# A change to a kernel

A Trainium2 kernel in Tile for eight cores. Each change is traced through the code before it is run; then its result is given, and at the end why.

## The inputs

From the reference program:

~~~python
D_MODEL = 1024
BATCH = 1
SEQ = 2048
DEPTH = 1
SSM_WIDTH = 512
SSM_GROUP = 16
SSM_GROUPS = SSM_WIDTH // SSM_GROUP
SSM_STATE = 64
ATT_HEADS = 8
ATT_HEAD_DIM = 64
ATT_WIDTH = ATT_HEADS * ATT_HEAD_DIM
KV_LATENT = 128
IDX_HEADS = 4
IDX_HEAD_DIM = 64
TOPK_MAX = 256
Q_BLOCK = 128
FFN_HIDDEN = ((-(-8 * D_MODEL // 3) + 255) // 256) * 256
IN_SIZES = (SSM_WIDTH, ATT_WIDTH, KV_LATENT, IDX_HEADS * IDX_HEAD_DIM, IDX_HEAD_DIM, IDX_HEADS, D_MODEL, D_MODEL)
D_IN = sum(IN_SIZES)
EPS = 1e-6
kernel_name = "hybrid_s5_dsa_swiglu_adaln"
~~~

The reference program's inputs, by name, type and shape, before any split over the cores:

~~~text
x: bfloat16 [1, 2048, 1024]
c: bfloat16 [1, 1024]
w_mod: bfloat16 [1, 1024, 6144]
b_mod: bfloat16 [1, 6144]
norm1_g: bfloat16 [1, 1024]
w_in: bfloat16 [1, 1024, 3524]
ssm_a_re: bfloat16 [1, 32, 64]
ssm_a_im: bfloat16 [1, 32, 64]
ssm_log_dt: bfloat16 [1, 32]
ssm_b_re: bfloat16 [1, 32, 64, 16]
ssm_b_im: bfloat16 [1, 32, 64, 16]
ssm_c_re: bfloat16 [1, 32, 16, 64]
ssm_c_im: bfloat16 [1, 32, 16, 64]
ssm_d: bfloat16 [1, 512]
w_ssm_glu: bfloat16 [1, 512, 2048]
b_ssm_glu: bfloat16 [1, 2048]
kv_norm_g: bfloat16 [1, 128]
idx_k_norm_g: bfloat16 [1, 64]
w_uk: bfloat16 [1, 128, 8, 64]
w_uv: bfloat16 [1, 128, 8, 64]
w_attn_proj: bfloat16 [1, 512, 1024]
w_out: bfloat16 [1, 1024, 1024]
norm2_g: bfloat16 [1, 1024]
w_ffn_gate: bfloat16 [1, 1024, 2816]
w_ffn_up: bfloat16 [1, 1024, 2816]
w_ffn_down: bfloat16 [1, 2816, 1024]
final_g: bfloat16 [1024]
~~~

## The kernel

This version passes the check below. Parts that the changes do not touch are left out, as marked.

~~~python
import math
import numpy as np
import concourse.bass as bass
from concourse import mybir
from concourse.replica_groups import PhysicalAddress, get_dma_mask_from_physical, logical_to_physical_core_id
F32 = mybir.dt.float32
BF16 = mybir.dt.bfloat16
F16 = mybir.dt.float16
ACT = mybir.ActivationFunctionType
OP = mybir.AluOpType
AX = mybir.AxisListType
CORES = ("core_a", "core_b", "hbm")
# ... lines 13 to 16 left out
TWO_PI = 2.0 * math.pi
D, HID, TOPK = 1024, 2816, 256
C_XS, C_Q, C_IX, C_GA = 0, 512, 1024, 1476
# ... lines 20 to 37 left out
def kernel(tc, ins, outs):
    nc = tc.nc
    out = outs[0]
    vec, act, pool, pe, sp = nc.vector, nc.scalar, nc.gpsimd, nc.tensor, nc.sync
    import contextlib
    st = contextlib.ExitStack()
    with st:
        cst = st.enter_context(tc.sbuf_pool(name="cst", bufs=1))
        sml = st.enter_context(tc.sbuf_pool(name="sml", bufs=2))
        wk = st.enter_context(tc.sbuf_pool(name="wk", bufs=2))
        big = st.enter_context(tc.sbuf_pool(name="big", bufs=1))
        ring = st.enter_context(tc.sbuf_pool(name="ring", bufs=1))
        phase = contextlib.ExitStack()
        st.enter_context(phase)
        def newpool(name):
            phase.close()
            return phase.enter_context(tc.sbuf_pool(name=name, bufs=1, reuse_waits="tile"))
        er = newpool("er")
        ps = st.enter_context(tc.psum_pool(name="ps", bufs=4))
        pl = st.enter_context(tc.psum_pool(name="pl", bufs=2))
        def T(shape, dt, name, p=cst, **kw):
            return p.tile(list(shape), dt, name=name, **kw)
        def mmps(name="mm"):
            return ps.tile([128, 512], F32, name=name, tag="mm")
        def allgather(dst, src, stream=None):
            with tc.collective(replica_groups=GROUPS, shared_outs=[dst], sems=1, stream=stream) as cc:
                (r,) = cc.sems
                n = len(src.shape) - 1
                f = " ".join("abcd"[:n])
                inc = cc.remote_dma_broadcast_einops(dst, src, remote_sem=r, repeat=f"R p {f} -> S p R {f}")
                cc.wait_inc(r, inc, acquire=[dst])
# ... lines 69 to 73 left out
                cc.wait_inc(r, inc, acquire=[dst])
        ET = mybir.EngineType
        start = contextlib.ExitStack()
        start.enter_context(tc.manual_schedule(engines={ET.PE, ET.Activation, ET.DVE, ET.Pool, ET.SP}))
        crw = T([8, 128], BF16, "crw")
        sp.dma_start(crw[:], ins["c"][0].rearrange("(k p) -> k p", p=128))
        pid = sp.partition_id()
        lvals = nc.inline_tensor(np.repeat(np.arange(8, dtype=np.float32)[:, None], 128, 1).reshape(8, 128, 1))
        lval = T([128, 1], F32, "lval")
        sp.dma_start(lval[:], lvals[bass.ds(pid, 1)].rearrange("o p f -> (o p) f"))
        wmod = T([128, 8, 768], BF16, "wmod", er, tag="w0")
        wmv = ins["w_mod"][0].rearrange("(k p) n -> p k n", p=128)
        sp.dma_start(wmod[:, 0:4], wmv[:, 0:4])
        act.dma_start(wmod[:, 4:8], wmv[:, 4:8])
        x_sb = T([128, 2, D], BF16, "x_sb", big)
        xv = ins["x"][0].rearrange("(t j l) d -> l j t d", l=8, j=128)
        sp.dma_start(x_sb[:], xv[bass.ds(pid, 1)].rearrange("o j t d -> (o j) t d"))
        def wview(name, c0=None, c1=None):
            v = ins[name][0]
            if c0 is not None:
                v = v[:, c0:c1]
            return v.rearrange("(k p) n -> p k n", p=128)
        wix = T([128, 8, N_IX], BF16, "wix", er)
        idf = T([128, 128], F32, "idf")
        pool.memset(idf[:], 0.0)
        pool.affine_select(out=idf[:], in_=idf[:], compare_op=OP.not_equal, fill=1.0, base=0,
                           pattern=[[-1, 128]], channel_multiplier=1)
        mhalf = T([128, 8], F32, "mhalf")
        pool.memset(mhalf[:], -0.5)
        ddB = T([128, 8, 256], F32, "ddB", er)
        pool.iota(ddB[:], pattern=[[1, 8], [8, 256]], base=-1024, channel_multiplier=-8,
                  allow_small_or_imprecise_dtypes=True)
        rows = T([46, 128], BF16, "rows")
        pool.dma_start(rows[24:30, :], ins["b_mod"][0].rearrange("(k p) -> k p", p=128))
        pool.dma_start(rows[8:16, :], ins["norm1_g"][0].rearrange("(k p) -> k p", p=128))
        pool.dma_start(rows[16:24, :], ins["norm2_g"][0].rearrange("(k p) -> k p", p=128))
        pool.dma_start(rows[30:46, :], ins["b_ssm_glu"][0].rearrange("(k p) -> k p", p=128))
        pool.dma_start(rows[0:8, :], ins["final_g"].rearrange("(k p) -> k p", p=128))
        def bcast(ap_1d, n, name):
            t = T([128, n], BF16, name)
            pool.dma_start(t[:], ap_1d.unsqueeze(0).broadcast_to([128, n]))
            return t
        gc = bcast(ins["kv_norm_g"][0], 128, "gc")
        gk = bcast(ins["idx_k_norm_g"][0], 64, "gk")
        def pt_(name, shape=(128, 4), p=cst):
            return T(list(shape), F32, name, p)
        def ptt(o, a, b, op):
            pool.tensor_tensor(out=o, in0=a, in1=b, op=op)
        def pts(o, a, s1, s2, o1, o2=None):
            if o2 is None:
# ... lines 124 to 139 stand in the diff
            v = ins[name][0].rearrange("(g s) " + pat + " -> s g " + pat, s=8)
            return v[bass.ds(pid, 1)].rearrange("o g " + pat + " -> (o g) " + pat)
        rws = T([12, 128], BF16, "rws")
        crow = T([64, 2, 2, 64], BF16, "crow")
        br = T([128, 4, 16], BF16, "br")
        bi = T([128, 4, 16], BF16, "bi")
        ldt = T([128, 4], BF16, "ldt")
        ldv = ins["ssm_log_dt"][0].rearrange("(g s) -> s g", s=8)[bass.ds(pid, 1)]
        sp.dma_start(ldt[:], ldv.broadcast_to([128, 4]))
        dre = mine("ssm_a_re", "p").unsqueeze(1).broadcast_to([4, 2, 64])
        dim_ = mine("ssm_a_im", "p").unsqueeze(1).broadcast_to([4, 2, 64])
        sp.dma_start(rws[0:4, :].rearrange("g (h p) -> g h p", h=2), dre)
        sp.dma_start(rws[4:8, :].rearrange("g (h p) -> g h p", h=2), dim_)
        dv = ins["ssm_d"][0].rearrange("(g s c) -> s g c", s=8, c=16)[bass.ds(pid, 1)].rearrange("o g c -> (o g) c")
        sp.dma_start(rws[8:12, :].rearrange("g (l c) -> g l c", l=8), dv.unsqueeze(1).broadcast_to([4, 8, 16]))
        for h in range(2):
            for bt, nm in ((br, "ssm_b_re"), (bi, "ssm_b_im")):
                sp.dma_start(bt[64 * h:64 * h + 64], mine(nm, "p c").rearrange("g p c -> p g c"))
        for i, nm in enumerate(("ssm_c_re", "ssm_c_im")):
            for g in range(4):
                sp.dma_start(crow[16 * g:16 * g + 16, i, 0, :], mine(nm, "c p")[g])
        idb = T([128, 128], BF16, "idb")
        vec.tensor_copy(idb[:], idf[:])
        ones_f = T([128, 128], F32, "ones_f")
        vec.memset(ones_f[:], 1.0)
        idh = T([128, 128], F16, "idh")
        vec.tensor_copy(idh[:], idf[:])
        ones_h = T([128, 128], F16, "ones_h")
        vec.memset(ones_h[:], 1.0)
        def rsqrt_pool(dst, src, w):
            pool.tensor_tensor(out=dst, in0=src, in1=mhalf[:, 0:w], op=OP.pow)
        tp = ps.tile([128, 512], BF16, name="tp", tag="mm")
        pe.transpose(tp[:, 0:8], crw[:, :], idb[0:8, 0:8])
        condf = T([128, 8], F32, "condf")
        act.activation(condf[:], tp[:, 0:8], ACT.Silu)
        cond2 = T([128, 8, 2], BF16, "cond2")
        vec.tensor_copy(cond2[:, :, 0], condf[:])
        vec.tensor_tensor(out=cond2[:, :, 1], in0=condf[:], in1=cond2[:, :, 0], op=OP.subtract)
        accA = T([128, 8, 128], F32, "accA", big)
        accB = T([128, 8, 256], F32, "accB", big, tag="accB")
        lvA = T([128, 1], F32, "lvA")
        vec.tensor_scalar(lvA[:], lval[:], -1024.0, None, op0=OP.add)
        ddd = T([128, 8, 128], F32, "ddd", er)
        dd2 = T([128, 8, 256], F32, "dd2", er)
        act.activation(dd2[:], ddB[:], ACT.Copy, scale=-DELTA * ACC)
        for acc, n, lv in ((accA, 128, lvA), (accB, 256, lval)):
            vec.tensor_scalar(acc[:], ddB[:, :, 0:n], lv[:, 0:1], NEG_S * ACC, op0=OP.is_gt, op1=OP.mult)
            if n == 128:
                vec.tensor_scalar(ddd[:], ddB[:, :, 0:n], 1024.0, -DELTA * ACC, op0=OP.add, op1=OP.mult)
                vec.tensor_tensor(out=acc[:], in0=acc[:], in1=ddd[:], op=OP.add)
        pms = []
        for kh in range(2):
            pm = pl.tile([128, 1024], F32, name="pm", tag="pb")
# ... lines 193 to 197 left out
        tp2 = ps.tile([128, 512], BF16, name="tp2", tag="mm")
# ... lines 199 to 205 left out
        vec.tensor_tensor(out=m6[:, 1], in0=m6[:, 0], in1=pms[1], op=OP.add)
        vec.tensor_tensor(out=mod6[:], in0=m6[:, 1, :, 0], in1=pvec[:, 24:30], op=OP.add)
        vec.tensor_tensor(out=mod6[:], in0=mod6[:], in1=m6[:, 1, :, 1], op=OP.add)
        mod = T([128, 8, 6], F32, "mod")
        allgather(mod[:], mod6[:])
# ... lines 211 to 215 left out
        edges = (-7.5 * DELTA, 2048.5 * DELTA)
        nedge = T([128, 2], F32, "nedge")
        cut4, edge4 = T([128, 4], F32, "cut4"), T([128, 4], F32, "edge4")
        for e in range(2):
            vec.memset(edge4[:, 2 * e:2 * e + 2], edges[e])
            for t in range(2):
                vec.memset(cut4[:, 2 * e + t:2 * e + t + 1], cuts[t])
        for e in range(2):
            vec.memset(nedge[:, e:e + 1], -edges[e])
        ssv = T([128, 2], F32, "ssv")
        sq = [T([128, D], BF16, f"sq{t}", er) for t in range(2)]
        rs1 = T([128, 2], F32, "rs1")
        xn = T([128, 2, D], F32, "xn", er)
        for t in range(2):
            act.activation(sq[t][:], x_sb[:, t, :], ACT.Square, accum_out=ssv[:, t:t + 1])
            vec.tensor_scalar(ssv[:, t:t + 1], ssv[:, t:t + 1], 1.0 / D, EPS, op0=OP.mult, op1=OP.add)
            rsqrt_pool(rs1[:, t:t + 1], ssv[:, t:t + 1], 1)
            vec.tensor_scalar(xn[:, t, :], x_sb[:, t, :], rs1[:, t:t + 1], None, op0=OP.mult)
        dtv = T([128, 4], F32, "dtv")
        act.activation(dtv[:], ldt[:], ACT.Exp)
        def wtile(name, shape, view, after=None, eng=vec):
            t = T(shape, BF16, name, ring, tag="w", bufs=RING)
            if after is not None:
                eng.tensor_copy(t[:, 0, 0:1], after)
            sp.dma_start(t[:], view)
            return t
        modf = mod[:].rearrange("p r i -> p (r i)")
        shift1, scale1, gate1 = modf[:, 0:8], modf[:, 8:16], modf[:, 16:24]
        shift2, scale2, gate2 = modf[:, 24:32], modf[:, 32:40], modf[:, 40:48]
        a1 = T([128, 8], F32, "a1")
        vec.scalar_tensor_tensor(out=a1[:], in0=scale1, scalar=1.0, in1=pvec[:, 8:16], op0=OP.add, op1=OP.mult)
        m24 = T([128, 24], BF16, "m24")
        for i, g_ in enumerate((gate1, gate2, fg)):
            vec.tensor_copy(m24[:, 8 * i:8 * i + 8], g_)
        a2 = T([128, 8], F32, "a2")
        vec.scalar_tensor_tensor(out=a2[:], in0=scale2, scalar=1.0, in1=pvec[:, 16:24], op0=OP.add, op1=OP.mult)
        gkm = T([128, 1], F32, "gkm")
        vec.tensor_reduce(out=gkm[:], in_=gk[:], axis=AX.X, op=OP.max, apply_absolute_value=True)
        uh = T([128, 8, 256], BF16, "uh", big)
        ul = T([128, 8, 256], BF16, "ul", er)
        pts_ = [pl.tile([128, 1024], F32, name="pix", tag="pb") for _ in range(2)]
        trs = {}
        def xtrans(t):
            for k in range(8):
                if t == 0 and k % 2 == 0:
                    tx = mmps("tx")
                    trs[k], trs[k + 1] = tx[:, 0:256], tx[:, 256:512]
                pe.transpose(trs[k][:, 128 * t:128 * t + 128], xn[:, t, 128 * k:128 * k + 128], idf[:])
        def proj(k):
            for t in range(2):
# ... lines 266 to 271 stand in the diff
        pe.matmul(svt, lhsT=rws[:, :], rhs=idb[0:12, 0:12], start=True, stop=True)
        xtrans(1)
        act.copy(svec[:], svt)
        trg = pt_("trg", (128, 4, 4, NP))
        are, aim = svec[:, 0:4], svec[:, 4:8]
        ar = pt_("ar", p=er)
        ptt(ar[:], are, dtv[:], OP.mult)
        tau = pt_("tau", p=er)
        ptt(tau[:], aim, dtv[:], OP.mult)
        pts(tau[:], tau[:], 1.0 / TWO_PI, None, OP.mult)
        rnd = pt_("rnd", p=er)
        pts(rnd[:], tau[:], MAGIC, MAGIC, OP.add, OP.subtract)
        ptt(tau[:], tau[:], rnd[:], OP.subtract)
        t8 = pt_("t8")
        pts(t8[:], tau[:], 8.0, None, OP.mult)
        pts(rnd[:], t8[:], MAGIC, MAGIC, OP.add, OP.subtract)
        ptt(t8[:], t8[:], rnd[:], OP.subtract)
        ang = pt_("ang", (128, 4, 4, NP), p=er)
        mg = pt_("mg", (128, 2, 4, NP))
        def outer(o, v, w):
            ptt(o, v.unsqueeze(1).broadcast_to([128, 4, NP]), w.unsqueeze(2).broadcast_to([128, 4, NP]), OP.mult)
        outer(ang[:, 0], nir[:], tau[:])
        outer(ang[:, 2], ni9[:], tau[:])
        for kd in (0, 2):
            pts(ang[:, kd], ang[:, kd], phi[:, kd // 2:kd // 2 + 1], None, OP.add)
        outer(mg[:, 0], nir[:], ar[:])
        outer(mg[:, 1], ni9[:], ar[:])
        for kd in (0, 2):
            pool.tensor_copy(ang[:, kd + 1], ang[:, kd])
            pts(ang[:, kd], ang[:, kd], 0.25, None, OP.add)
        angf = ang[:].rearrange("p a g n -> p (a g n)")
        rnd2 = pt_("rnd2", (128, 16 * NP), p=er)
        pts(rnd2[:], angf, MAGIC, MAGIC, OP.add, OP.subtract)
        ptt(angf, angf, rnd2[:], OP.subtract)
        lb = pt_("lb", (128, 2, 4))
        lba = pt_("lba", (128, 2, 4), p=er)
        pts(lba[:, 1], tau[:], 0.0, None, OP.add)
        pts(lba[:, 0], tau[:], 0.25, None, OP.add)
        lbr = pt_("lbr", (128, 2, 4), p=er)
        pts(lbr[:], lba[:], MAGIC, MAGIC, OP.add, OP.subtract)
        ptt(lba[:], lba[:], lbr[:], OP.subtract)
        pool.tensor_copy(crow[:, :, 1, :], crow[:, :, 0, :])
        for k in range(8):
            ut = T([128, 256], F32, "ut", wk, tag="w", bufs=11)
            act.activation(ut[:], trs[k], ACT.Identity, scale=a1[:, k:k + 1], bias=shift1[:, k:k + 1])
            vec.tensor_copy(uh[:, k, :], ut[:])
            vec.tensor_tensor(out=ul[:, k, :], in0=ut[:], in1=uh[:, k, :], op=OP.subtract)
            proj(k)
            if k == 3:
                wxs = wtile("wxs", [128, 8, 512], wview("w_in", C_XS, C_XS + 512), uh[:, 3, 0:1])
                wq = wtile("wq", [128, 8, 512], wview("w_in", C_Q, C_Q + 512), uh[:, 3, 0:1])
                wuk = T([128, 512], BF16, "wuk", big)
                sp.dma_start(wuk[:], ins["w_uk"][0].rearrange("c h d -> c (h d)"))
                wuv = T([128, 512], BF16, "wuv", big)
                sp.dma_start(wuv[:], ins["w_uv"][0].rearrange("c h d -> c (h d)"))
        act.activation(mg[:], mg[:], ACT.Exp)
        act.activation(trg[:].rearrange("p a g n -> p (a g n)"), angf, ACT.Sin, scale=TWO_PI)
        act.activation(lb[:], lba[:], ACT.Sin, scale=TWO_PI)
        vec.tensor_tensor(out=accB[:], in0=accB[:], in1=dd2[:], op=OP.add)
        xst = T([128, 4, 256], BF16, "xst", big, tag="xst")
        pxs = []
        def xs_proj(gp, g2):
            if g2 == 0:
                pxs.append(mmps("px"))
            g = 2 * gp + g2
            for k in range(8):
                pe.matmul(pxs[gp][:, 256 * g2:256 * g2 + 256], lhsT=wxs[:, k, 128 * g:128 * g + 128], rhs=uh[:, k, :], start=(k == 0), stop=(k == 7))
        def xs_copy(gp):
            act.copy(xst[:, 2 * gp:2 * gp + 2, :].rearrange("p a b -> p (a b)"), pxs[gp][:])
# ... lines 341 to 347 stand in the diff
        s8 = T([128, 2, 4], F32, "s8")
        r8 = T([128, 2, 4], F32, "r8")
        for t in range(2):
            act.activation(jq[:, 128:192], pts_[t][:, 384:448], ACT.Square, scale=0.125, accum_out=stk[:, t:t + 1])
        vec.tensor_scalar(stk[:], stk[:], EPS, None, op0=OP.add)
        rsqrt_pool(rk_[:], stk[:], 2)
        def q_squares(t):
            for h in range(4):
                act.activation(jq[:, 0:64], pts_[t][:, 128 + 64 * h:192 + 64 * h], ACT.Square, accum_out=s8[:, t, h:h + 1])
        q_squares(0)
        def inv_norm(t):
            vec.tensor_scalar(s8[:, t], s8[:, t], 1e-30, None, op0=OP.add)
            rsqrt_pool(r8[:, t], s8[:, t], 4)
        kth = ps.tile([128, 1024], F16, name="kth", tag="mm")
        kn = T([128, 2, 64], F32, "kn", sml)
        kc = T([128, 2, 128], F16, "kc", sml)
        cnf = T([128, 2, 128], F32, "cnf", er)
        for t in range(2):
            vec.scalar_tensor_tensor(out=kn[:, t], in0=pts_[t][:, 384:448], scalar=rk_[:, t:t + 1], in1=gk[:], op0=OP.mult, op1=OP.mult)
        q_squares(1)
        vec.tensor_copy(kc[:, :, 0:64], kn[:])
        vec.tensor_tensor(out=kc[:, :, 64:128], in0=kn[:], in1=kc[:, :, 0:64], op=OP.subtract)
        inv_norm(0)
        for t in range(2):
            pe.transpose(kth[:, 128 * t:128 * t + 128], kc[:, t], idh[:])
        act.copy(kts[:], kth[:, 0:256])
        for t in range(2):
            act.activation(jq[:, 0:128], pts_[t][:, 0:128], ACT.Square, scale=128.0 ** -0.5, accum_out=stc[:, t:t + 1])
        KT = T([128, 8, 256], F16, "KT", big, tag="KT")
        allgather(KT[:], kts[:])
        inv_norm(1)
        vec.tensor_scalar(stc[:], stc[:], EPS, None, op0=OP.add)
        rsqrt_pool(rc_[:], stc[:], 2)
        xs_proj(1, 0)
        qhl = T([128, 2, 4, 256], F16, "qhl", big, tag="qhl")
        qhT, qlT = qhl[:, 0], qhl[:, 1]
        qls = []
        def q_ops(t):
            qn = T([128, 4, 64], F32, "qn", sml)
            qh = T([128, 4, 2, 64], F16, "qh", sml)
            qnb = qn[:].unsqueeze(2).broadcast_to([128, 4, 2, 64])
            qlo = T([128, 4, 2, 64], F16, "qlo", sml)
            qls.append(qlo)
            def tr(src, dst):
                th = ps.tile([128, 512], F16, name="thq", tag="mm")
                for h in range(4):
                    pe.transpose(th[:, 128 * h:128 * h + 128], src[:, h].rearrange("p a b -> p (a b)"), idh[:])
                return lambda: act.copy(dst[:, :, 128 * t:128 * t + 128], th[:].rearrange("p (h q) -> p h q", h=4))
            return [lambda: vec.scalar_tensor_tensor(out=qn[:], in0=pts_[t][:, 128:384].rearrange("p (h d) -> p h d", d=64), scalar=QS,
                                                     in1=r8[:, t, :].unsqueeze(2).broadcast_to([128, 4, 64]), op0=OP.mult, op1=OP.mult),
                    lambda: vec.tensor_copy(qh[:], qnb),
                    lambda: (vec, pool)[t].tensor_tensor(out=qlo[:], in0=qnb, in1=qh[:], op=OP.subtract),
                    lambda: tr(qh, qhT), lambda: tr(qlo, qlT)]
        qa, qb = q_ops(0), q_ops(1)
        wrow = T([128, 2, 4], F32, "wrow")
        wa = T([128, 2, 4], F32, "wa", sml)
        wsum = T([128, 2], F32, "wsum", sml)
        wn = T([128, 2, 4], F32, "wn", sml)
        lo = T([128, 2], F32, "lo", sml)
        qa[0]()
        qa[1]()
        qa[3]()()
        qa[2]()
        vec.tensor_tensor(out=wa[:], in0=s8[:], in1=r8[:], op=OP.mult)
# ... lines 412 to 440 stand in the diff
        pw2 = T([128, NIT + 1], F32, "pw2")
        sp.dma_start(pw2[:], ptab[:, :])
        idx9 = T([128, 9], F32, "idx9")
        pool.iota(idx9[:], pattern=[[2, 9]], base=0, channel_multiplier=0, allow_small_or_imprecise_dtypes=True)
        mone = T([128, 4], F32, "mone")
# ... lines 446 to 456 stand in the diff
        pts(lo[:], lo[:], gkm[:, 0:1], 8.02 * QS / ACC, OP.mult, OP.mult)
# ... lines 458 to 484 stand in the diff
            tcp = ps.tile([128, 512], BF16, name="tcp", tag="mm")
# ... lines 486 to 498 stand in the diff
        m8 = pt_("m8", p=md)
        pool.tensor_copy(m8[:], mg[:, 1, :, 8])
        den = pt_("den", p=md)
        tq = pt_("tq", p=md)
        ptt(den[:], are, are, OP.mult)
# ... lines 504 to 517 stand in the diff
        def tiny(name, w=1):
            return T([128, w], F32, name, sml, tag=name, bufs=2)
        def countA(neg_thr, c, jk=jkA):
            act.activation(jk[:], accs[0], ACT.Sign, scale=1.0 / ACC, bias=neg_thr, accum_out=c)
        cs2 = T([128, 2, 2], F32, "cs2", sml)
        for e in range(2):
            countA(nedge[:, e:e + 1], cs2[:, e, 0:1])
        act.activation(lng[:, 0], lng[:, 1], ACT.Identity, bias=actc[:, 0:1])
        lnrs = {}
        for hf in (0, 1):
            lnrs[hf] = T([128, 4, 256], F32, f"lnr{hf}", md, tag=("lnr", "Ep")[hf])
            act.activation(lnrs[hf][:], lng[:, hf], ACT.Identity, bias=actc[:, 1:2])
            act.activation(lnrs[hf][:], lnrs[hf][:], ACT.Identity, bias=actc[:, 2:3])
        lm1 = pt_("lm1", p=md)
        pts(lm1[:], lb[:, 0], -1.0, None, OP.add)
        cre = pt_("cre", p=md)
        cim = pt_("cim", p=md)
        ptt(cre[:], lm1[:], are, OP.mult)
        ptt(tq[:], lb[:, 1], aim, OP.mult)
        ptt(cre[:], cre[:], tq[:], OP.add)
        ptt(cre[:], cre[:], den[:], OP.mult)
        ptt(cim[:], lb[:, 1], are, OP.mult)
        ptt(tq[:], lm1[:], aim, OP.mult)
        ptt(cim[:], cim[:], tq[:], OP.subtract)
        ptt(cim[:], cim[:], den[:], OP.mult)
        def bc16(a):
            return a.unsqueeze(2).broadcast_to([128, 4, 16])
        bbr = pt_("bbr", (128, 4, 16), p=md)
        bbi = pt_("bbi", (128, 4, 16), p=md)
        tb = pt_("tb", (128, 4, 16), p=md)
        ptt(bbr[:], br[:], bc16(cre[:]), OP.mult)
        ptt(tb[:], bi[:], bc16(cim[:]), OP.mult)
        ptt(bbr[:], bbr[:], tb[:], OP.subtract)
        ptt(bbi[:], bi[:], bc16(cre[:]), OP.mult)
        ptt(tb[:], br[:], bc16(cim[:]), OP.mult)
        ptt(bbi[:], bbi[:], tb[:], OP.add)
        WET = T([128, 4, 8, 16], BF16, "WET", md)
        WSWT = T([128, 4, 8, 16], BF16, "WSWT", md)
        WY = T([128, 4, 9, 16], BF16, "WY", md)
        WY2 = T([128, 4, 9, 16], BF16, "WY2", md)
        def pair(dst, n, terms, op):
            os_ = []
            for q, (kd, coef) in enumerate(terms):
                o = T([128, 4, 9, 16], F32, f"pr{q}", md, tag=f"pr{q}")
                ptt(o[:, :, 0:n, :], coef.unsqueeze(2).broadcast_to([128, 4, n, 16]),
                    trg[:, kd, :, 0:n].unsqueeze(3).broadcast_to([128, 4, n, 16]), OP.mult)
                os_.append(o[:, :, 0:n, :])
            ptt(dst[:], os_[0], os_[1], op)
        pair(WET, 8, ((0, bbr[:]), (1, bbi[:])), OP.subtract)
        X = T([128, 4, 256], BF16, "X", big, tag="X")
        alltoall(X[:].rearrange("p g j -> p (g j)"), xst[:].rearrange("p g j -> p (g j)"))
        pair(WSWT, 8, ((1, bbr[:]), (0, bbi[:])), OP.add)
        for hf in (0, 1):
            ptt(lng[:, hf], lng[:, hf], lnrs[hf][:], OP.subtract)
        pair(WY, 9, ((2, crt[:, 0]), (3, crt[:, 1])), OP.subtract)
        def f_cst():
            act.activation(cst_t[:], lng[:], ACT.Sin, scale=TWO_PI)
        CTt, STt = cst_t[:, 0], cst_t[:, 1]
        wide = T([128, 2048], F32, "wide", md)
        w16 = wide[:].bitcast(F16)
# ... lines 578 to 580 left out
        wukT = T([128, 4, 128], BF16, "wukT", md)
        qT = T([128, 4, 256], F16, "qT", md, tag="zc")
        qlat = T([128, 8, 256], F16, "qlat", big)
        qlv = qlat[:].rearrange("p (a b) j -> p a b j", b=2)
        def f_wuk():
            tw = ps.tile([128, 512], BF16, name="tw", tag="mm")
            for hp in range(4):
                pe.transpose(tw[:, 128 * hp:128 * hp + 128], wuk[:, 128 * hp:128 * hp + 128], idb[:])
            act.copy(wukT[:].rearrange("p a b -> p (a b)"), tw[:])
        def f_q(gp):
            pq = mmps("pq")
# ... lines 592 to 596 left out
            act.copy(qT[:, 2 * gp:2 * gp + 2, :].rearrange("p a b -> p (a b)"), pq[:])
        def f_ql(h2, hh):
            pa = mmps("pqa")
# ... lines 600 to 604 left out
        sga = T([128, 8, 256], BF16, "sga", big, tag="qhl")
        sgb = T([128, 8, 256], BF16, "sgb", big)
        pgs = {}
        def f_gmm(i):
            pgs[i] = pg = pl.tile([128, 1024], F32, name="pg", tag="pb")
            for f in range(4):
                for k in range(8):
                    pe.matmul(pg[:, 256 * f:256 * f + 256], lhsT=wg[i][:, k, 128 * f:128 * f + 128], rhs=uh[:, k, :],
# ... lines 613 to 616 left out
        gbc = T([128, 3, D], BF16, "gbc", big)
        mrow = T([24, 128], BF16, "mrow")
        def f_row():
            tpm = ps.tile([128, 512], BF16, name="tpm", tag="mm")
            pe.transpose(tpm[0:24, 0:128], m24[:], idb[:])
            act.copy(mrow[:], tpm[0:24, 0:128])
# ... lines 623 to 626 left out
        def f_we(src, nm):
            dst = T([128, 4, 128], BF16, nm, md, tag="wsw" if nm == "WSW" else nm)
            wes[nm] = dst
            tt_ = ps.tile([128, 512], BF16, name="tt_", tag="mm")
            for g in range(4):
                pe.transpose(tt_[:, 128 * g:128 * g + 128], src[:, g].rearrange("p l c -> p (l c)"), idb[:])
            act.copy(dst[:].rearrange("p g m -> p (g m)"), tt_[:])
        ss = {}
        WT = T([128, 4, 128], BF16, "WT", md)
        def f_toep():
            fpad = T([128, 4, 240], BF16, "fpad", md)
            ypad = T([128, 4, 256], BF16, "ypad", md)
# ... lines 639 to 642 left out
            ss["dgd"] = dgd = T([128, 4, 128], BF16, "dgd", md, tag="dgd")
            for g in range(4):
                pts(dgd[:, g, :], idf[:], svec[:, 8 + g:9 + g], None, OP.mult)
            pool.tensor_copy(fpad[:, :, 112:128], WET[:, :, 7, :])
            pool.tensor_copy(ypad[:, :, 128:256], WY[:, :, 0:8, :].rearrange("p g l c -> p g (l c)"))
        def f_ptz():
            (fpad, ypad), dgd = ss["pads"], ss["dgd"]
            ptz = pl.tile([128, 1024], F32, name="ptz", tag="pb")
# ... lines 651 to 655 left out
            act.copy(WT[:].rearrange("p g m -> p (g m)"), ptz[:, 0:512])
        def f_ep(gp):
            if gp == 0:
                ss["Ep"] = T([128, 4, 256], F32, "Ep", md, tag="Ep")
                ss["Zs"] = T([128, 4, 256], F32, "Zs", md, tag="lnr")
                pool.memset(ss["Zs"][:, :, 0:1], 0.0)
            pe1, pe2 = mmps("pe1"), mmps("pe2")
# ... lines 663 to 667 left out
            t1 = T([128, 512], F32, "t1", md, tag="rl", bufs=RLB)
            ev = ss["Ep"][:, sl].rearrange("p a b -> p (a b)")
# ... lines 670 to 672 left out
        def f_zs(gp):
            Ep, Zs = ss["Ep"], ss["Zs"]
            for g in (2 * gp, 2 * gp + 1):
                vec.tensor_tensor_scan(out=Zs[:, g, 1:256], data0=m8[:, g:g + 1].broadcast_to([128, 255]), data1=Ep[:, g, 0:255],
                                       initial=0.0, op0=OP.mult, op1=OP.add)
            if gp == 0:
                ss["zc"] = T([128, 4, 256], BF16, "zc", md, tag="zc")
                ss["zsn"] = T([128, 4, 256], BF16, "zsn", md, tag="zsn")
# ... lines 681 to 685 left out
        gy = T([128, 4, 256], BF16, "gy", big, tag="xst")
        def f_y(gp):
            py = mmps("py")
# ... lines 689 to 708 left out
        vec.tensor_tensor(out=lt_[:], in0=csf, in1=cut4[:], op=OP.is_lt)
        vec.tensor_tensor(out=ge[:], in0=csf, in1=cut4[:], op=OP.is_ge)
        for m6_, on, big_ in ((m6lo, lt_, NEG), (m6hi, ge, -NEG)):
            vec.scalar_tensor_tensor(out=m6_[:, 0:2].rearrange("p e t -> p (e t)"), in0=on[:], scalar=big_, in1=edge4[:], op0=OP.mult, op1=OP.add)
        vec.tensor_reduce(out=lo2[:], in_=m6lo[:].rearrange("p e t -> p t e"), axis=AX.X, op=OP.max)
        vec.tensor_reduce(out=hi2[:], in_=m6hi[:].rearrange("p e t -> p t e"), axis=AX.X, op=OP.min)
        vec.tensor_tensor(out=wd2[:], in0=hi2[:], in1=lo2[:], op=OP.subtract)
        wts = [T([128, NIT + 1], F32, f"wt{t}", sml, bufs=1) for t in range(2)]
        wt1 = wts[1]
        tt1 = tiny("ttB")
        vec.scalar_tensor_tensor(out=tt1[:], in0=wd2[:, 1:2], scalar=0.5, in1=lo2[:, 1:2], op0=OP.mult, op1=OP.add)
        vec.scalar_tensor_tensor(out=ttA[:], in0=wd2[:, 0:1], scalar=-0.5, in1=lo2[:, 0:1], op0=OP.mult, op1=OP.subtract)
# ... lines 721 to 740 left out
        for i in range(NIT):
# ... lines 742 to 758 left out
            if ib == NST - 1:
# ... lines 760 to 774 left out
                if i + 1 < NIT:
                    wt = T([128, NIT + 1], F32, "wtB", sml, bufs=1)
# ... lines 777 to 784 left out
        mbA = T([128, 1024], BF16, "mbA", big)
        mbB = T([128, 2048], BF16, "mbB", big)
        mbs = (mbA, mbB)
        counts = {}
        def finish(t):
# ... lines 790 to 802 left out
            def count(i):
                jk = jkA if t == 1 else T([128, 1024], BF16, "jkC", at, tag="hn", bufs=2)
                act.activation(jk[:], accs[t][:, 1024 * i:1024 * i + 1024], ACT.Sign, scale=1.0 / ACC, bias=nhi[:, 0:1], accum_out=c[:, i:i + 1])
# ... lines 806 to 809 left out
            else:
                y = T([128, 1024], F32, "yA", big, tag="KT")
# ... lines 812 to 848 left out
        wglu = [wtile(f"wglu{i}", [128, 2, 2048], wview("w_ssm_glu")[:, 2 * i:2 * i + 2, :]) for i in range(2)]
        wap = wtile("wap", [128, 4, 1024], wview("w_attn_proj"))
        wo = [wtile(f"wo{i}", [128, 4, 1024], wview("w_out")[:, 4 * i:4 * i + 4, :]) for i in range(2)]
        GY = T([128, 4, 256], BF16, "GY", big, tag="X")
        alltoall(GY[:].rearrange("p g j -> p (g j)"), gy[:].rearrange("p g j -> p (g j)"))
        yss = T([128, 8, 256], BF16, "yss", big)
# ... lines 855 to 857 left out
        def glu(f):
            pv = mmps("pv")
            for half in range(2):
                for g in range(4):
                    c0 = 1024 * half + 128 * f
                    pe.matmul(pv[:, 256 * half:256 * half + 256], lhsT=wglu[g // 2][:, g % 2, c0:c0 + 128], rhs=GY[:, g, :],
                              start=(g == 0), stop=(g == 3))
            sg = T([128, 256], F32, "sg", wk, tag="w", bufs=11)
            act.activation(sg[:], pv[:, 256:512], ACT.Tanh, scale=0.5, bias=hb[:, f:f + 1])
            sv = T([128, 256], F32, "sv", wk, tag="w", bufs=11)
            act.activation(sv[:], pv[:, 0:256], ACT.Identity, bias=pvec[:, 30 + f:31 + f])
            svs[f] = (sg, sv)
        svs = {}
        def glu_gate(f):
            sg, sv = svs.pop(f)
# ... lines 873 to 875 left out
        def logits_half(n, hf):
# ... lines 877 to 879 left out
            pb = pl.tile([128, 1024], F32, name="pb", tag="pb")
            for q2 in range(2):
                r0 = (hf * 2 + q2) * rsl
                pe.matmul(pb[:, 512 * q2:512 * q2 + 512], lhsT=qlat[:, h, 128 * t:128 * t + 128],
                          rhs=cT[:, r0:r0 + rsl, 0:w], start=True, stop=True)
            hs[n].setdefault("pb", []).append(pb)
        heads = [(t, h) for t in (1, 0) for h in range(8)]
        hs = [{} for _ in heads]
# ... lines 888 to 894 left out
        for _ in finB:
# ... lines 896 to 900 left out
        at = newpool("at")
        attT = T([128, 4, 256], BF16, "attT", big)
        pairs, oTs = {}, {}
        def a_mask(n):
            t, h = heads[n]
            o = hs[n]["o"] = 1024 * (n % 2) if t == 0 else 0
            ng = hs[n - 1]["ng"] if o else T([128, 2048], F32, "ng", at, tag="ng", bufs=2)
            m0 = -NEG
            for hf, pb in enumerate(hs[n]["pb"]):
                m1 = T([128, 1], F32, "m1", sml, tag="m1", bufs=6)
                vec.tensor_tensor_reduce(out=ng[:, o + 1024 * hf:o + 1024 * hf + 1024], in0=pb[:], in1=mbs[t][:, 1024 * hf:1024 * hf + 1024],
                                         scale=-1.0, scalar=m0, op0=OP.add, op1=OP.min, accum_out=m1[:])
                m0 = m1[:, 0:1]
            hs[n].update(ng=ng, m=m0)
        def a_exp(n):
            t, h = heads[n]
            tot = 1024 * (t + 1)
            if n % 2 == 0:
                pairs[n // 2] = dict(Z=T([128, 2], F32, "Z", sml, tag="Z", bufs=3), PT=T([128, 16, 2, 128], F16, "PT", at, tag="PT", bufs=2))
            o = hs[n]["o"]
            P = hs[n - 1]["P"] if o else T([128, 2048], F16, "P", at, tag="P", bufs=2)
            act.activation(P[:, o:o + tot], hs[n]["ng"][:, o:o + tot], ACT.Exp, scale=-1.0, bias=hs[n]["m"],
                           accum_out=pairs[n // 2]["Z"][:, n % 2:n % 2 + 1])
            hs[n]["P"] = P
        def a_trans(n):
            t, h = heads[n]
            hs[n]["tr"] = []
            for k8 in range(t + 1):
                tr = ps.tile([128, 8, 128], F16, name="tr", tag="mm")
                o = hs[n]["o"] + 1024 * k8
                for j in range(8):
                    pe.transpose(tr[:, j, :], hs[n]["P"][:, o + 128 * j:o + 128 * j + 128], idh[:])
                hs[n]["tr"].append(tr)
        def a_evict(n, dve=False):
            t, h = heads[n]
            for k8, tr in enumerate(hs[n]["tr"]):
# ... lines 937 to 939 left out
                else:
                    act.copy(o, tr[:])
        def a_sums(p):
            z = pairs[p]
            vec.reciprocal(z["Z"][:], z["Z"][:])
            dgz = T([128, 2, 128], F16, "dgz", sml)
            for i in range(2):
                pool.tensor_scalar(dgz[:, i, :], idh[:], z["Z"][:, i:i + 1], None, op0=OP.mult)
            z["dgz"] = dgz
        def a_bcast(p):
            z = pairs[p]
            z["pz"] = pz = mmps("pz")
            pe.matmul(pz[:, 0:256], lhsT=ones_h[:], rhs=z["dgz"][:].rearrange("p h q -> p (h q)"), start=True, stop=True)
            z["zb"] = T([128, 256], F32, "zb", at, tag="zb", bufs=2)
        def a_zcopy(p):
            z = pairs[p]
            act.copy(z["zb"][:], z["pz"][:, 0:256])
        def a_values(p):
# ... lines 958 to 960 left out
            z["po"] = po = mmps("po")
            for kt in range(nkt):
                cw = cN[:, kt, 0, :] if t == 0 else cN[:, kt // 2, kt % 2, :]
                pe.matmul(po[:, 0:256], lhsT=cw, rhs=z["PT"][:, kt].rearrange("p h q -> p (h q)"), start=(kt == 0), stop=(kt == nkt - 1))
        def a_scale(p):
            t = heads[2 * p][0]
            z = pairs[p]
            if t not in oTs:
                oTs[t] = T([128, 8, 128], F16, "oT", at, tag="oT", bufs=2)
# ... lines 970 to 972 left out
        def a_out(t):
            pu = mmps("pu")
# ... lines 975 to 977 left out
            act.copy(attT[:, :, 128 * t:128 * t + 128], pu[:].rearrange("p (a q) -> p a q", a=4))
        mg_ = T([128, 8, 256], BF16, "mrg", at)
        h = T([128, 2, D], F32, "h", big, tag="accB")
        u2s = [T([128, 4, 256], BF16, "u2a", big, tag="KT"), T([128, 4, 256], BF16, "u2b", big, tag="qhl")]
# ... lines 982 to 986 left out
        def m_pp(t):
            ms["pp"] = {f: mmps("pp") for f in ((0, 4, 6) if t == 0 else (0, 4))}
# ... lines 989 to 1002 left out
        def m_wo(t, c0, c1):
            b0 = 512 * (c0 // 512) if t == 1 else c0
            if c0 == b0:
                ms[t, b0] = pl.tile([128, 1024], F32, name="pw", tag="pb") if t == 1 else mmps("pw")
# ... lines 1007 to 1015 left out
        def m_sq(t, q, c0, c1):
            sqh = T([128, 768], BF16, "sqh", at, tag="sqh")
            act.activation(sqh[:, 0:c1 - c0], h[:, t, c0:c1], ACT.Square, scale=D ** -0.5, accum_out=ms["v", t][:, q:q + 1])
        def m_norm(t):
# ... lines 1020 to 1023 left out
            hn = T([128, D], BF16, "hn", at, tag="hn", bufs=2)
            if t == 1:
                act.activation(hn[:], h[:, t, :], ACT.Copy, scale=r[:, 0:1])
# ... lines 1027 to 1029 left out
        def m_u2t(t):
            ms["tu"] = []
            for a in range(2):
                tu = ps.tile([128, 512], BF16, name="tu", tag="mm")
# ... lines 1034 to 1036 left out
        def m_u2e(t):
            for k in range(8):
                o, i_ = u2(k, 128 * t, 128 * t + 128), ms["tu"][k // 4][:, 128 * (k % 4):128 * (k % 4) + 128]
                if (k >= 4) != (t == 1):
                    act.activation(o, i_, ACT.Identity, scale=a2[:, k:k + 1], bias=shift2[:, k:k + 1])
                else:
                    vec.tensor_scalar(o, i_, a2[:, k:k + 1], shift2[:, k:k + 1], op0=OP.mult, op1=OP.add)
        def gup(ch):
            w = T([128, 2, 8, 256], BF16, "wgu", ring, tag="w", bufs=RING)
# ... lines 1046 to 1049 left out
        for s in range(16):
# ... lines 1051 to 1060 left out
            if s == 1:
                stepA_count(T([128, 1024], BF16, "jkC", at, tag="hn", bufs=2))
# ... lines 1063 to 1121 left out
        hid1 = T([128, 2 * NPRE, 128], BF16, "hid1", big, tag="xst")
        def ffn1(i):
            pf = mmps("pf")
# ... lines 1125 to 1128 left out
            sl_ = T([128, 256], F32, "sl_", wk, tag="w", bufs=11)
            act.activation(sl_[:, 0:128], pf[:, 0:128], ACT.Silu)
            act.copy(sl_[:, 128:256], pf[:, 128:256])
# ... lines 1132 to 1155 left out
        for ch in range(11):
            wg_ = wgu[ch] if ch < NPRE else gup(ch)
            c1 = 128 if ch < NPRE else 256
            for i2 in range(2):
                pf = mmps("pf")
# ... lines 1161 to 1164 left out
                sl_ = T([128, 256], F32, "sl_", wk, tag="w", bufs=11)
# ... lines 1166 to 1168 left out
        for i in range(6):
            kn_ = 4 if i < 5 else 2
            w = T([128, 4, D], BF16, "wd", ring, tag="w", bufs=RING)
# ... lines 1172 to 1177 left out
        for t in range(2):
            for c0, c1 in cols[t]:
                pd = mmps("pd")
# ... lines 1181 to 1184 left out
        def tail(t, ob):
            hf = T([128, D], F32, "hf", lt, tag="hf", bufs=2)
# ... lines 1187 to 1189 left out
            for i, (c0, c1) in enumerate(cols[t]):
                cs = slice(c0, c1)
                tmp = T([128, 512], F32, "tgl", lt, bufs=2)
                vec.tensor_tensor(out=tmp[:, 0:c1 - c0], in0=pds[t][i][:, 0:c1 - c0], in1=gbc[:, 1, cs], op=OP.mult)
                vec.tensor_tensor(out=h[:, t, cs], in0=tmp[:, 0:c1 - c0], in1=h[:, t, cs], op=OP.add)
                if i >= n - 2:
                    a = 0 if i == n - 2 else c0
                    act.activation(sqt[:, 0:c1 - a], h[:, t, a:c1], ACT.Square, scale=D ** -0.5, accum_out=v[:, i - n + 2:i - n + 3])
# ... lines 1198 to 1201 left out
            for i, o in enumerate(ob):
                src = hf[:, osz[t] * i:osz[t] * i + osz[t]]
                if i % 2:
                    act.activation(o[:], src, ACT.Copy, scale=r[:, 0:1])
# ... lines 1206 to 1233 left out
~~~

## The check

Each version is built for the chip and then run in the instruction-level simulator with its race detector on. The run must end, and the outputs must be finite and agree with the reference within bounds. A version can fail by a data race, a semaphore race, a deadlock, NaN or inf, wrong values, a read of memory that it has not written, or a refusal by the build. The simulator fills memory that was never written with NaN and refuses most reads of bytes that still belong to an earlier tile. Tile gives a tile its slot at its first write; tiles of one tag take their slots in the order in which the code first writes them, while other ready work may be reordered; a deadlock over slots is found when the kernel is built.

## Change 1, to the kernel above

~~~diff
--- before.py
+++ after.py
@@ -124,16 +124,6 @@
                 pool.tensor_scalar(o, a, s1, None, op0=o1)
             else:
                 pool.tensor_scalar(o, a, s1, s2, op0=o1, op1=o2)
-        ni9 = pt_("ni9", (128, 9), p=er)
-        pool.iota(ni9[:], pattern=[[1, 9]], base=0, channel_multiplier=0, allow_small_or_imprecise_dtypes=True)
-        phi = pt_("phi", (128, 2), p=er)
-        pool.memset(phi[:], 0.0)
-        pool.memset(phi[64:128, 0:1], -0.25)
-        pool.memset(phi[64:128, 1:2], 0.25)
-        NP = 9
-        nir = pt_("nir", (128, NP), p=er)
-        pool.iota(nir[:], pattern=[[-1, NP]], base=7, channel_multiplier=0, allow_small_or_imprecise_dtypes=True)
-        pool.memset(nir[:, 8:9], 0.0)
         pool.memset(wix[:, 0, 0:1], 0.0)
         sp.dma_start(wix[:], wview("w_in", C_IX, C_IX + N_IX))
         def mine(name, pat):
@@ -266,6 +256,16 @@
                 for i, u in enumerate((uh, ul)):
                     pe.matmul(pts_[t][:, 0:N_IX], lhsT=u[:, k, 128 * t:128 * t + 128], rhs=wix[:, k, :],
                               start=(k == 0 and i == 0), stop=(k == 7 and i == 1))
+        ni9 = pt_("ni9", (128, 9), p=er)
+        pool.iota(ni9[:], pattern=[[1, 9]], base=0, channel_multiplier=0, allow_small_or_imprecise_dtypes=True)
+        phi = pt_("phi", (128, 2), p=er)
+        pool.memset(phi[:], 0.0)
+        pool.memset(phi[64:128, 0:1], -0.25)
+        pool.memset(phi[64:128, 1:2], 0.25)
+        NP = 9
+        nir = pt_("nir", (128, NP), p=er)
+        pool.iota(nir[:], pattern=[[-1, NP]], base=7, channel_multiplier=0, allow_small_or_imprecise_dtypes=True)
+        pool.memset(nir[:, 8:9], 0.0)
         svec = T([128, 12], F32, "svec")
         svt = pts_[1][:, 512:524]
         xtrans(0)
@@ -341,7 +341,7 @@
         xs_proj(0, 0)
         xs_proj(0, 1)
         kts = T([128, 256], F16, "kts", er)
-        kvs = T([128, 512], F16, "kvs", er)
+        kvs = T([128, 512], F16, "kvs", wk, tag="w", bufs=11)
         stk, stc = T([128, 2], F32, "stk"), T([128, 2], F32, "stc")
         rk_, rc_ = T([128, 2], F32, "rk_"), T([128, 2], F32, "rc_")
         jq = T([128, 192], BF16, "jq")
@@ -412,29 +412,21 @@
         qb[0]()
         for t in range(2):
             vec.tensor_tensor(out=wa[:, t, :], in0=wa[:, t, :], in1=pts_[t][:, 448:452], op=OP.mult)
+        qb[1]()
         qa[4]()()
         xs_proj(1, 1)
         xs_copy(0)
+        qb[2]()
         for t in range(2):
             act.activation(cnf[:, t], pts_[t][:, 0:128], ACT.Copy, scale=rc_[:, t:t + 1])
         pool.tensor_tensor(out=kvs[:, 256:512].rearrange("p (t c) -> p t c", t=2), in0=cnf[:], in1=gc[:].unsqueeze(1).broadcast_to([128, 2, 128]), op=OP.mult)
-        cth = ps.tile([128, 1024], F16, name="cth", tag="mm")
-        for t in range(2):
-            pe.transpose(cth[:, 128 * t:128 * t + 128], kvs[:, 256 + 128 * t:384 + 128 * t], idh[:])
-        act.copy(kvs[:, 0:256], cth[:, 0:256])
-        kv = T([128, 8, 512], F16, "kv", big)
-        allgather(kv[:], kvs[:])
-        cT = kv[:, :, 0:256]
-        cN = kv[:, :, 256:512].rearrange("p r (t c) -> p r t c", t=2)
         vec.tensor_reduce(out=wsum[:], in_=wa[:], axis=AX.X, op=OP.add, apply_absolute_value=True)
-        qb[1]()
         vec.tensor_scalar(wsum[:], wsum[:], gkm[:, 0:1], 8.5, op0=OP.mult, op1=OP.mult)
         vec.tensor_scalar(wsum[:], wsum[:], 1e-30, None, op0=OP.add)
         vec.reciprocal(wsum[:], wsum[:])
         for t in range(2):
             vec.tensor_scalar(wrow[:, t, :], wa[:, t, :], wsum[:, t:t + 1], SPAN * ACC / QS, op0=OP.mult, op1=OP.mult)
-        qb[2]()
-        wg = [wtile(f"wg{i}", [128, 8, 512], wview("w_in", C_GA + 512 * i, C_GA + 512 * (i + 1)), KT[:, 0, 0:1], pool) for i in range(4)]
+        wg = [wtile(f"wg{i}", [128, 8, 512], wview("w_in", C_GA + 512 * i, C_GA + 512 * (i + 1)), KT[:, 0, 0:1]) for i in range(4)]
         wgv, wuv_ = wview("w_ffn_gate"), wview("w_ffn_up")
         wdv = ins["w_ffn_down"][0].rearrange("(k p) n -> p k n", p=128)
         ptab = nc.inline_tensor(np.repeat((2.0 ** -np.arange(NIT + 1, dtype=np.float32))[None], 128, 0))
@@ -446,11 +438,6 @@
         pool.memset(mone[:], -1.0)
         m6lo, m6hi = T([128, 3, 2], F32, "m6lo"), T([128, 3, 2], F32, "m6hi")
         md = newpool("md")
-        lng = T([128, 2, 4, 256], F32, "lng", md)
-        nio = pt_("nio", (128, 256), p=md)
-        pool.iota(nio[:], pattern=[[1, 256]], base=0, channel_multiplier=0, allow_small_or_imprecise_dtypes=True)
-        for g in range(4):
-            pts(lng[:, 1, g, :], nio[:], t8[:, g:g + 1], None, OP.mult)
         pts(wn[:], wrow[:], 0.0, None, OP.min)
         ptt(wn[:, :, 0:2], wn[:, :, 0:2], wn[:, :, 2:4], OP.add)
         ptt(lo[:], wn[:, :, 0], wn[:, :, 1], OP.add)
@@ -458,27 +445,30 @@
         pts(m6lo[:, 2], lo[:], -(2.0 ** -10) * SPAN, None, OP.add)
         pts(m6hi[:, 2], lo[:], (1.0 - 2.0 ** -10) * SPAN, None, OP.add)
         tiles = ((accA, 128, 1024), (accB, 256, 2048))
-        def score(t, s0=0, s1=99):
-            step = -1
+        steps = [0]
+        def score(t, h, r0, on_pool=False):
             acc, n, tot = tiles[t]
             rs_ = 512 // n
-            for h, r0 in [(h, r0) for q in range(8 - 2 * rs_, -1, -2 * rs_) for h in range(4) for r0 in (q, q + rs_)]:
-                step += 1
-                if not s0 <= step < s1:
-                    continue
-                pi = mmps("pi") if step % 2 == 0 else pl.tile([128, 1024], F32, name="pi", tag="pb")[:, 0:512]
-                kr = KT[:, r0:r0 + rs_, 0:n]
-                pv = pi if step % 2 else pi[:]
-                pe.matmul(pv, lhsT=qhT[:, h, 128 * t:128 * t + 128], rhs=kr, start=True, stop=False)
-                pe.matmul(pv, lhsT=qlT[:, h, 128 * t:128 * t + 128], rhs=kr, start=False, stop=True)
+            steps[0] += 1
+            pi = mmps("pi")[:] if steps[0] % 2 else pl.tile([128, 1024], F32, name="pi", tag="pb")[:, 0:512]
+            kr = KT[:, r0:r0 + rs_, 0:n]
+            pe.matmul(pi, lhsT=qhT[:, h, 128 * t:128 * t + 128], rhs=kr, start=True, stop=False)
+            pe.matmul(pi, lhsT=qlT[:, h, 128 * t:128 * t + 128], rhs=kr, start=False, stop=True)
+            av = acc[:, r0:r0 + rs_, :].rearrange("p r j -> p (r j)")
+            if on_pool:
+                rl = T([128, 4, 256], F32, "rlp", md, tag=("lnr", "Ep")[h % 2])[:, 0:2].rearrange("p a b -> p (a b)")
+                act.activation(rl, pi, ACT.Relu)
+                pool.tensor_scalar(rl, rl, wrow[:, t, h:h + 1], None, op0=OP.mult)
+                pool.tensor_tensor(out=av, in0=av, in1=rl, op=OP.add)
+            else:
                 rl = T([128, 512], F32, "rl", md, tag="rl", bufs=RLB)
-                act.activation(rl[:], pv, ACT.Relu)
-                av = acc[:, r0:r0 + rs_, :].rearrange("p r j -> p (r j)")
-                if t == 1 and r0 == 6:
-                    act.activation(rl[:], rl[:], ACT.Copy, scale=wrow[:, t, h:h + 1])
-                    pool.tensor_tensor(out=av, in0=av, in1=rl[:], op=OP.add)
-                else:
-                    vec.scalar_tensor_tensor(out=av, in0=rl[:], scalar=wrow[:, t, h:h + 1], in1=av, op0=OP.mult, op1=OP.add)
+                act.activation(rl[:], pi, ACT.Relu)
+                vec.scalar_tensor_tensor(out=av, in0=rl[:], scalar=wrow[:, t, h:h + 1], in1=av, op0=OP.mult, op1=OP.add)
+        todo = [(0, h, r0) for h in range(4) for r0 in (0, 4)] + [(1, h, 4) for h in range(4)]
+        todo += [(1, h, r0) for h in range(4) for r0 in (0, 2)]
+        def score_n(n):
+            for _ in range(n):
+                score(*todo.pop(0))
         crt = pt_("crt", (128, 2, 4, 16), p=md)
         crn = pt_("crn", (128, 2, 4, 16), p=md)
         def ctab(i):
@@ -486,13 +476,35 @@
             pe.transpose(tcp[:, 0:64], crow[:, i].rearrange("p a b -> p (a b)"), idb[0:64, 0:64])
             act.copy(crt[:, i].rearrange("p g c -> p (g c)"), tcp[:, 0:64])
             act.mul(crn[:, i].rearrange("p g c -> p (g c)"), tcp[:, 0:64], -1.0)
-        score(0, 0, 2)
-        qb_copies = [qb[3](), qb[4]()]
-        score(0, 2, 4)
-        qb_copies[0]()
-        score(0, 4, 6)
-        qb_copies[1]()
-        score(0, 6)
+        score_n(1)
+        for f in [qb[3](), qb[4]()]:
+            f()
+        score_n(1)
+        cth = ps.tile([128, 1024], F16, name="cth", tag="mm")
+        for t in range(2):
+            pe.transpose(cth[:, 128 * t:128 * t + 128], kvs[:, 256 + 128 * t:384 + 128 * t], idh[:])
+        act.copy(kvs[:, 0:256], cth[:, 0:256])
+        kv = T([128, 8, 512], F16, "kv", big)
+        allgather(kv[:], kvs[:])
+        cT = kv[:, :, 0:256]
+        cN = kv[:, :, 256:512].rearrange("p r (t c) -> p r t c", t=2)
+        score(1, 0, 6, True)
+        score_n(4)
+        score(1, 1, 6, True)
+        score_n(4)
+        score(1, 2, 6, True)
+        xs_copy(1)
+        score_n(4)
+        score(1, 3, 6, True)
+        ctab(0)
+        score_n(3)
+        ctab(1)
+        score_n(3)
+        lng = T([128, 2, 4, 256], F32, "lng", md)
+        nio = pt_("nio", (128, 256), p=md)
+        pool.iota(nio[:], pattern=[[1, 256]], base=0, channel_multiplier=0, allow_small_or_imprecise_dtypes=True)
+        for g in range(4):
+            pts(lng[:, 1, g, :], nio[:], t8[:, g:g + 1], None, OP.mult)
         for hf in range(2):
             ptt(trg[:, 2 * hf:2 * hf + 2], trg[:, 2 * hf:2 * hf + 2], mg[:, hf].unsqueeze(1).broadcast_to([128, 2, 4, NP]), OP.mult)
         ptt(lb[:], lb[:], mg[:, 1, :, 1].unsqueeze(1).broadcast_to([128, 2, 4]), OP.mult)
@@ -504,14 +516,6 @@
         ptt(tq[:], aim, aim, OP.mult)
         ptt(den[:], den[:], tq[:], OP.add)
         pool.tensor_tensor(out=den[:], in0=den[:], in1=mone[:], op=OP.pow)
-        score(1, 0, 2)
-        xs_copy(1)
-        score(1, 2, 6)
-        score(1, 6, 7)
-        ctab(0)
-        score(1, 7, 10)
-        ctab(1)
-        score(1, 10)
         accs = [a[:].rearrange("p r j -> p (r j)") for a in (accA, accB)]
         cst_t = lng
         jkA = T([128, 1024], BF16, "jkA", md, tag="rl", bufs=RLB)
~~~

### Trace

1. The diff, hunk by hunk.
 - Hunk 1 removes `ni9`, `phi`, `NP` and `nir` (pool `er`) from the setup.
 - Hunk 2 puts the same lines after `proj`, before `svec`.
 - Hunk 3 moves `kvs` from `er` to pool `wk`, tag `"w"`, `bufs=11`.
 - Hunk 4 advances `qb[1]()` and `qb[2]()`, removes the `cth` and `kv` block, and turns the seed copy of `wg` from `pool` to the default `vec`.
 - Hunk 5 removes the first writes of `lng` and `nio` at the opening of `md`.
 - Hunk 6 rewrites `score` to do one block, adds an `on_pool` form on tags `"lnr"`/`"Ep"`, and adds `todo` and `score_n`.
 - Hunk 7 gives a new interleaving: scores, `qb` copies, `cth`, `allgather(kv)`, `xs_copy(1)`, `ctab`, then `lng`.
 - Hunk 8 removes the old `score(1, ...)` calls with their `xs_copy(1)` and `ctab`.

2. Moved constants: is any name read before its new place? The printed readers, among them `trg = pt_("trg", (128, 4, 4, NP))`, `outer`, `phi[:, kd // 2:...]` and `rnd2`, are all after `svec`. `pool.memset(nir[:, 8:9], 0.0)` still follows the iota that fills all nine columns. `phi` is zeroed on all 128 partitions before the two partial memsets. The `wix` memset and its DMA keep their order. The left-out lines between the two places cannot be read; no printed use lies there.

3. `kvs`: why it moves, and does the new slot hold? `newpool("md")` closes `er`, and `cth` now reads `kvs` after that, so `er` would be illegal. In `wk`, a `ut` is 256 × 4 = 1024 bytes and `kvs` is 512 × 2 = 1024 bytes, so the slot size stays. Eight `ut` plus one `kvs` makes 9 of 11 slots. Later users `sg`/`sv` come 16 in number, after the gather's code; their reuse of this slot waits on the accessors of `kvs`, the gather included, which Tile tracks. The first write is `pool.tensor_tensor(out=kvs[:, 256:512]...)`; the transposes read exactly columns 256 to 511. `act.copy(kvs[:, 0:256], cth[:, 0:256])` fills the other half before `allgather(kv[:], kvs[:])`. All 512 columns are written.

4. What else in `er` is touched after `md` opens? `cnf` is last read by the pool multiply before it. `t8`, `mg`, `trg`, `lb`, `svec` are in `cst` (`pt_` defaults to `cst`). `crow` is `cst`; `qn`, `qh`, `qlo` are `sml`; `qhl`, `KT`, `accA`, `accB` are `big`. Nothing printed in `er` is read late.

5. `qb` order. `qb[0]()` writes `qn`, `qb[1]()` copies to `qh`, `qb[2]()` on `pool` subtracts into `qlo`, then `qb[3]`, `qb[4]` transpose. `sml` has `bufs=2`, and each of these names has two tiles, t = 0 and 1, so no slot has to be recycled. Pool reads only SBUF here, as the Trainium skill's PSUM page requires.

6. Does every score block get done once? For t = 0, `rs_` = 512 / 128 = 4, and blocks r0 = 0, 4 for four heads make 8. For t = 1, `rs_` = 2: r0 = 4 gives four, r0 = 0 and 2 give eight, all in `todo`: 8 + 4 + 8 = 20. The calls take 1 + 1 + 4 + 4 + 4 + 3 + 3 = 20. The four r0 = 6 blocks are explicit with `True`. The total is 24, against 8 + 16 before. Per block the heads still go 0, 1, 2, 3, so each accumulator's sum order is kept. The pool form multiplies after Relu and then adds, the same arithmetic that `ACT.Copy` with scale and a pool add gave for r0 = 6.

7. Does any t = 1 score run before its queries? The first is `score(1, 0, 6, True)`, after `for f in [qb[3](), qb[4]()]: f()`, which writes columns 128 to 255 of `qhT` and `qlT`. The t = 0 blocks need `qa[3]` and `qa[4]`, both done earlier. This closes.

8. PSUM slots. `steps[0]` is 1 on the first call, so `mmps`; 2 gives `pl`; 3 `mmps`; 24 `pl`. Tag `"pb"` had two `pix` tiles; their last readers are `qb[0]`, the `wa` multiply and the `cnf` activations, all earlier in code. Tag `"mm"` has 4 slots: at the `cth` allocation, `px` of `xs_proj(1, ...)` holds one until `xs_copy(1)`, step 1's `pi` one, and two `thq`. `cth` needs one freed: step 1's Relu on ScalarE frees it, and that Relu depends only on its two matmuls and a `rl` slot. The `thq` copies follow on ScalarE and need only PE. Could ScalarE stand on something later? `act.copy(kvs[:, 0:256], ...)` needs the transposes, which need the pool multiply, which needs `cnf`, already issued. No cycle. With `px` held, three slots rotate until `xs_copy(1)`; each `pi` is freed by its own Relu.

9. New Pool path. `rl` is `[:, 0:2]` of a `[128, 4, 256]` F32 tile, flattened to [128, 512]; `act.activation(rl, pi, ACT.Relu)` writes just what Pool reads. `pool.tensor_scalar(rl, rl, wrow[...], None, op0=OP.mult)` has SBUF operands and a [128, 1] scalar, the form `a_sums` also uses. The next `pool.tensor_tensor` reads the same partitions the same Q7 core wrote, so the cross-core warning of the Trainium skill's GPSIMD page does not bite, and Tile adds the wait for the dependence anyway.

10. Tags `"lnr"` and `"Ep"` have one slot each. Write order on `"lnr"`: h = 0, h = 2, `lnrs[0]`, `Zs`. On `"Ep"`: h = 1, h = 3, `lnrs[1]`, `Ep`. Each is 4096 bytes, so no growth. The h = 2 Relu waits for Pool to finish h = 0. Before that on Pool stand the `wn`, `lo`, `m6lo`, `m6hi` ops and whatever the gather issues, none of which needs a later ScalarE instruction. Is the next `lng` work a blocker? It now comes after all four pool scores, so it cannot hold them up. `lnrs` writes come after `lng[:, 0]`. No cycle.

11. `accB` from two engines: Pool writes ranks 6 and 7, VectorE 4 and 5, 0 and 1, 2 and 3. The regions are disjoint, and Tile tracks both. `accB`'s `dd2` add precedes. Its later readers follow in code.

12. Seed copies on `vec`: `eng.tensor_copy(t[:, 0, 0:1], after)` waits for `KT`'s gather and for a ring slot. VectorE's next score work needs `KT` too. Is there a slot cycle? `RING` is left out. `wxs` is finished by `xs_proj(1, 1)`, earlier on PE, so one freed slot is harmless. `wq` is read only by the later `f_q`; a ring of 4 would make VectorE wait on it. Yet the earlier version put that same wait on Pool, ahead of the pool adds of score(1), which precede `f_q` on PE, so it would have stuck likewise under code order. That argues for enough slots, though `RING` itself is not printed.

13. The gather order stays `mod`, `KT`, `kv`, `X` on every core; `kv` has its own tag in `big`. `cT` and `cN` are defined before `logits_half` and `a_values`. Their wait goes with the moved call, `cc.wait_inc(r, inc, acquire=[dst])`, so no wait is lost.

14. `lng` later: `lng[:, 1, g, :]` is filled for g = 0 to 3 before `act.activation(lng[:, 0], lng[:, 1], ...)`; `cst_t = lng` also follows. `xs_copy(1)` and both `ctab` calls precede their readers, `alltoall(X...)` and `pair(WY, ...)`.

15. Weighing: no fault was found. The riskiest new access is the `kvs` read after `er` closes, closed by its tile `T([128, 512], F16, "kvs", wk, tag="w", bufs=11)`. The remaining doubt is the ring and the left-out lines. The forecast is a pass.

Verdict before the run: it passes the check (chance of passing: 87 in 100).

### Result

The version passed the check.

## Why change 1 passed

A near version deadlocked:

~~~text
concourse.bass_interp.DeadlockException: Deadlock detected!
Tile cth_637 (needed by I-638, InstMatmult from kernel.py::485) is waiting for a slot of tag 'mm' of pool 'ps' (bufs=4); all of that tag's slots are held by pi_613, px_520, thq_619, thq_624.
If the tiles on a line above must be live at the same time, raise bufs= for their tag or give some of them another tag.
Core 0, ins I-601, BassTilePoolBoundary (release boundary of pool er) from kernel.py::53 deadlocked waiting for instruction I-638, InstMatmult from kernel.py::485 to complete in instruction I-601
[cut]
~~~

From that version to this one:

~~~diff
--- before.py
+++ after.py
@@ -342,5 +342,5 @@
         xs_proj(0, 1)
         kts = T([128, 256], F16, "kts", er)
-        kvs = T([128, 512], F16, "kvs", er)
+        kvs = T([128, 512], F16, "kvs", wk, tag="w", bufs=11)
         stk, stc = T([128, 2], F32, "stk"), T([128, 2], F32, "stc")
         rk_, rc_ = T([128, 2], F32, "rk_"), T([128, 2], F32, "rc_")
~~~

The easiest place to break is the life of `kvs` across `md = newpool("md")`. `newpool` runs `phase.close()` on `er`, yet the `cth` transposes now read `kvs` after that call. The line that keeps this right is `kvs = T([128, 512], F16, "kvs", wk, tag="w", bufs=11)`: no printed `er` tile then has a reader behind the boundary.

The near version differs only in keeping `kvs` in `er`. Its message gives two legs: I-601, the release boundary of `er`, waits for I-638; I-638 needs `cth_637`, for which the four `mm` slots are held by `pi_613`, `px_520`, `thq_619` and `thq_624`. The closing leg is likely this, since the message is cut: `act.activation(rl[:], pi, ACT.Relu)` must free `pi_613`, but its `rl` is an `md` tile and waits for the space of `er`. The `thq` copies stand behind that Relu on ScalarE, and `px_520` is freed only by the later `xs_copy(1)`.

The deciding rule, from the code and the message: a closed phase pool's space is released only after its last reader, so that reader must not depend on work in the pool that follows. Before the change, `cth` and its transposes stood ahead of `newpool("md")`, which protected `kvs` in `er`.

On a chip. No chip run of this version is shown, and a pass in the simulator leaves that open.

The trace in hindsight. The forecast was right. Steps 3 and 4 decided it: step 3 saw that `kvs` has to leave `er`, and step 4 found no other late `er` reader.

Step 3 is false in "so `er` would be illegal": the message shows a release boundary waiting for I-638 and a deadlock, not a forbidden read.

Step 8 is incomplete in "that Relu depends only on its two matmuls and a `rl` slot": `rl` is the first `md` tile written after the boundary, so the Relu likely also depends on the release of `er`. Its four slot holders do match the message.

Step 12 rested on the unprinted `RING`; the pass settles that doubt for the build.

To carry over. When a read is moved past the closing of a phase pool, check whether that read waits, through a PSUM slot, for an instruction that writes a tile of the next phase's pool.
